# A change to a kernel

A Trainium2 kernel in raw Bass. Each change is traced through the code before it is run; then its result is given, and at the end why.

## The inputs

From the reference program:

~~~python
D_MODEL = 1024
BATCH = 1
SEQ = 1024
DEPTH = 1
DEC_BATCH = 8
DEC_SEQ = 4
PAST_LEN = 4096
PAGE_SIZE = 128
N_HEADS = 16
HEAD_DIM = 64
N_KV_HEADS = 4
GROUP = N_HEADS // N_KV_HEADS
WINDOW = 128
ATTN_BLOCK = 128
ROPE_THETA = 10000.0
Q_W = N_HEADS * HEAD_DIM
KV_W = N_KV_HEADS * HEAD_DIM
D_CONV = 1024
CONV_WIDTH = 3
PEER_HEADS = 8
N_KEYS = 128
N_EXPERTS = N_KEYS * N_KEYS
PEER_TOPK = 16
PEER_QDIM = 256
PEER_HALF = PEER_QDIM // 2
PEER_BLOCK = 128
IN_SIZES = (Q_W, KV_W, KV_W, D_CONV, D_CONV, D_CONV, D_MODEL, D_MODEL)
D_IN = Q_W + 2 * KV_W + 3 * D_CONV + 2 * D_MODEL
EPS = 1e-6
NEG = -1e30
kernel_name = 'hybrid_swa_shortconv_peer_adaln_step'
_drawn_inputs = setup_inputs
def setup_inputs(seed: int = 0) -> dict:
    key = jax.random.key(seed)
    ks = jax.random.split(key, 24)
    f = jnp.float32
    nrm = lambda k, shp, s: jax.random.normal(k, shp, f) * s
    return {
        'x_prompt': nrm(ks[0], (BATCH, SEQ, D_MODEL), 1.0),
        'x_sample': nrm(ks[1], (DEC_BATCH, DEC_SEQ, D_MODEL), 1.0),
        'c_prompt': nrm(ks[2], (BATCH, D_MODEL), 1.0),
        'c_sample': nrm(ks[3], (DEC_BATCH, D_MODEL), 1.0),
        'cache_win_k': nrm(ks[4], (DEPTH, DEC_BATCH, WINDOW, N_KV_HEADS, HEAD_DIM), 1.0),
        'cache_win_v': nrm(ks[5], (DEPTH, DEC_BATCH, WINDOW, N_KV_HEADS, HEAD_DIM), 1.0),
        'state_conv': nrm(ks[6], (DEPTH, DEC_BATCH, CONV_WIDTH - 1, D_CONV), 0.5),
        'w_ada': nrm(ks[7], (DEPTH, D_MODEL, 6 * D_MODEL), 0.5 * D_MODEL ** -0.5),
        'b_ada': nrm(ks[8], (DEPTH, 6 * D_MODEL), 0.01),
        'norm1': 1.0 + nrm(ks[9], (DEPTH, D_MODEL), 0.02),
        'w_in': nrm(ks[10], (DEPTH, D_MODEL, D_IN), D_MODEL ** -0.5),
        'q_norm': 1.0 + nrm(ks[11], (DEPTH, HEAD_DIM), 0.02),
        'k_norm': 1.0 + nrm(ks[12], (DEPTH, HEAD_DIM), 0.02),
        'attn_sinks': nrm(ks[13], (DEPTH, N_HEADS), 0.5),
        'conv_w': nrm(ks[14], (DEPTH, CONV_WIDTH, D_CONV), CONV_WIDTH ** -0.5),
        'w_attn_o': nrm(ks[15], (DEPTH, Q_W, D_MODEL), Q_W ** -0.5),
        'w_conv_o': nrm(ks[16], (DEPTH, D_CONV, D_MODEL), D_CONV ** -0.5),
        'w_out': nrm(ks[17], (DEPTH, D_MODEL, D_MODEL), D_MODEL ** -0.5),
        'norm2': 1.0 + nrm(ks[18], (DEPTH, D_MODEL), 0.02),
        'w_peer_q': nrm(ks[19], (DEPTH, D_MODEL, PEER_HEADS * PEER_QDIM), D_MODEL ** -0.5),
        'peer_sub_keys': nrm(ks[20], (DEPTH, PEER_HEADS, 2, N_KEYS, PEER_HALF), PEER_HALF ** -0.5),
        'peer_u': nrm(ks[21], (DEPTH, N_EXPERTS, D_MODEL), D_MODEL ** -0.5),
        'peer_v': nrm(ks[22], (DEPTH, N_EXPERTS, D_MODEL), PEER_HEADS ** -0.5),
    }
def setup_inputs(seed=0):
    import zlib
    import numpy as np
    out = dict(_drawn_inputs(seed))
    spreads = {}
    factors = {'b_ada': 3.142, 'q_norm': 8.0, 'k_norm': 3.129, 'attn_sinks': 64.0, 'norm2': 6.605}
    for name, (base, spread) in spreads.items():
        noise = np.random.default_rng([zlib.crc32(name.encode()), seed]).standard_normal(out[name].shape)
        drawn = base * np.exp(spread * noise) if base else spread * noise
        out[name] = __import__('jax').numpy.asarray(drawn.astype(out[name].dtype))
    for name, factor in factors.items():
        out[name] = (out[name] * factor).astype(out[name].dtype)
    return out
~~~

## The kernel

This version passes the check below. Parts that the changes do not touch are left out, as marked.

~~~python
from contextlib import ExitStack
import numpy as np
import concourse.bass as bass
from concourse import mybir
ALU = mybir.AluOpType
ACT = mybir.ActivationFunctionType
F32 = mybir.dt.float32
F32R = mybir.dt.float32r
U32 = mybir.dt.uint32
AX = mybir.AxisListType.X
P = 128
D = 1024
DK = D // P
SEQ = 1024
DEC_B, DEC_T = 8, 4
NS = DEC_B * DEC_T
T = SEQ + NS
NT = SEQ // P
PAST = 4096
NH, NKV, HD = 16, 4, 64
GRP = NH // NKV
NQK = NH + NKV
WIN = 128
KVW = NKV * HD
QKVW = NH * HD + 2 * KVW
QKW = NQK * HD
CB = T // 3
PH, TOPK, NKEYS, PHALF = 8, 16, 128, 128
# ... lines 29 to 36 left out
def hold(eng, sem, value):
    eng.wait_ge(sem, value)
    if not isinstance(value, int):
        eng.nop(nofuse=True)
class Steps:
    def __init__(self, eng, sem, base=0, own=False):
        self.eng, self.sem, self.base, self.n, self.own = eng, sem, base, 0, own
    def did(self, ins):
        self.n += 1
        return ins.then_inc(self.sem, 1)
    def wait(self):
        if self.own:
            hold(self.eng, self.sem, self.base + self.n)
        else:
            self.eng.wait_ge(self.sem, self.base + self.n)
def bc(ap, shape):
    return ap.to_broadcast(shape)
def tile_cols(i):
    return bass.ds(i * P, P) if not isinstance(i, int) else slice(i * P, i * P + P)
def tile_rows(i, rows):
    if isinstance(i, int):
        return slice(i * P, i * P + rows)
    return bass.ds(i * P, rows)
class Memory:
    def __init__(self, nc, ctx):
        self.nc, self.ctx, self.nums = nc, ctx, []
    def sb(self, name, shape, dt=F32):
        return self.ctx.enter_context(self.nc.sbuf_tensor(name, shape, dt))
    def ps(self, name, shape):
        return self.ctx.enter_context(self.nc.psum_tensor(name, shape, F32))
# ... lines 67 to 70 left out
def mods_stage(nc, d, ident, hT, attnT):
    with ExitStack() as ctx:
        m = Memory(nc, ctx)
        NR = 1 + DEC_B
        RW = 4
# ... lines 76 to 80 left out
        early, late = hT.rearrange("p k n -> p (k n)"), attnT.rearrange("p k n -> p (k n)")
# ... lines 82 to 86 left out
        acc = [m.ps(f"acc{b}", [P, 512]) for b in range(2)]
        total = [m.ps(f"total{b}", [NS, 512]) for b in range(2)]
# ... lines 89 to 113 left out
        def _(act):
            act.wait_ge(c_loaded, 16)
            nc.scalar.activation(cth[:], cT[:], ACT.Tanh, scale=0.5).then_inc(c_tanh, 1)
            for n in range(NMOD):
# ... lines 118 to 120 left out
                nc.scalar.activation(parts[n % 2][:], acc[n % 2][:], ACT.Copy).then_inc(parts_ready, 1)
        @block.vector
        def _(dve):
# ... lines 124 to 126 left out
            nc.vector.scalar_tensor_tensor(now, cth[:], 1.0, cT[:], ALU.add, ALU.mult).then_inc(silu_step, 1)
# ... lines 128 to 130 left out
            for n in range(NMOD):
                cols = slice(n * 512, (n + 1) * 512)
                dve.wait_ge(summed, n + 1)
                nc.vector.tensor_tensor(mod[:, cols], total[n % 2][0:NR, :], bias[:, cols], ALU.add).then_inc(mod_added, 1)
            dve.wait_ge(mod_added, NMOD)
            for s, first in ((0, D), (1, 4 * D)):
                part = mod[:, first:first + D]
                nc.vector.scalar_tensor_tensor(part, part, 1.0, norms[:, s, :], ALU.add, ALU.mult).then_inc(mods_ready, 1)
        @block.tensor
        def _(pe):
            pe.wait_ge(silu_ready, 1)
            pe.wait_ge(rows_loaded, 48)
            def products(n):
# ... lines 144 to 146 left out
                for k in range(DK):
                    at = NS * (k % 4)
                    mm = nc.tensor.matmul(acc[n % 2][at:at + NS, :], csil[:, k, :], w[n % RW][:, k, :], start=(k < 4), stop=(k >= 4))
                mm.then_inc(acc_ready, 1)
# ... lines 151 to 161 left out
def qkv_attn_stage(nc, d, ident, w_qkv, hT, attnT, qk_s, v_s):
    with ExitStack() as ctx:
# ... lines 164 to 169 left out
        gain = m.sb("gain", [P, QKW])
        cos = m.sb("cos", [P, HD])
        sin = m.sb("sin", [P, HD])
        mask = m.sb("mask", [P, 2, 2 * P])
        sinks = m.sb("sinks", [P, NH])
        half = m.sb("neg_half", [P, NQK])
        ss = m.sb("ss", [P, 1])
        rs = m.sb("rs", [P, 1])
# ... lines 178 to 191 stand in the diff
        es = m.sb("exp_sink", [P, NH])
# ... lines 193 to 204 stand in the diff
        x_squared, rms_step, rms_ready, h_step, h_ready = s("x_squared"), s("rms_step"), s("rms_ready"), s("h_step"), s("h_ready")
        psT_full, psT_free = s("psT_full"), s("psT_free")
        hT_copied = s("hT_copied")
        qkv_mult, qkv_moved = s("qkv_mult"), s("qkv_moved")
# ... lines 209 to 233 stand in the diff
        def xrows(i, rows):
            return d["x"][tile_rows(i, rows), :]
        @block.sync
        def _(sp):
            sp.dma_start(x[:], xrows(0, P)).then_inc(x_loaded, 16)
            sp.dma_start(g1[:], d["modrows"][0:1, D:2 * D].partition_broadcast(P).rearrange("p a n -> p (a n)")).then_inc(rows_loaded, 16)
            sp.dma_start(sh1[:], d["modrows"][0:1, 0:D].partition_broadcast(P).rearrange("p a n -> p (a n)")).then_inc(rows_loaded, 16)
            sp.dma_start(gain[:], d["gain"].partition_broadcast(P)).then_inc(rows_loaded, 16)
            sp.dma_start(sinks[:], d["sinks"].partition_broadcast(P)).then_inc(rows_loaded, 16)
            sp.dma_start(mask[:], d["mask"]).then_inc(rows_loaded, 16)
            def load_tables(i, rows):
                if later(i):
                    sp.wait_ge(roped, i)
# ... lines 247 to 251 left out
            for c in range(3):
                cols = slice(c * 512, (c + 1) * 512)
# ... lines 254 to 257 left out
            def step(i, rows1, rows2, rows3):
                if rows3 == NS:
                    sp.wait_ge(h_ready, NT)
                    for dst, col in ((g1, D), (sh1, 0)):
                        for b in range(DEC_B):
                            sp.dma_start(dst[b * DEC_T:(b + 1) * DEC_T, :],
                                         d["modrows"][1 + b:2 + b, col:col + D].partition_broadcast(DEC_T).rearrange("p a n -> p (a n)")
                                         ).then_inc(rows_loaded, 16)
# ... lines 266 to 274 stand in the diff
        @block.scalar
        def _(act):
            act.wait_ge(consts, 3)
            def square_x(i, rows):
                act.wait_ge(x_loaded, 16 * (i + 1))
                if later(i):
                    act.wait_ge(psT_full, use_h(i - 1))
                nc.scalar.activation(h[0:rows, :], x[0:rows, :], ACT.Square, accum_out=ss[0:rows, :]).then_inc(x_squared, 1)
            def move_T(dst, src, use):
                act.wait_ge(psT_full, use)
                nc.scalar.activation(dst, src, ACT.Copy).then_inc(psT_free, 1)
            def move_h(i, rows):
                if later(i):
                    act.wait_ge(qkv_mult, 3 * i)
                    act.wait_ge(hT_copied, i)
                move_T(hTc[:, :, 0:rows], psT[:, :, 0:rows], use_h(i))
            def move_qkv(i, c, rows):
                act.wait_ge(qkv_mult, 3 * i + c + 1)
                if c == 0 and later(i):
                    act.wait_ge(qkv_read, i)
                    act.wait_ge(v_kept, i)
                nc.scalar.activation(qkv[0:rows, c * 512:(c + 1) * 512], psQ[c % 2][0:rows, :], ACT.Copy).then_inc(qkv_moved, 1)
            def square_qk(i, rows):
                act.wait_ge(qkv_moved, 3 * (i + 1))
                if later(i):
                    act.wait_ge(roped, i)
# ... lines 301 to 306 stand in the diff
                                         accum_out=rsum[:, hd:hd + 1]).then_inc(exps, 1)
                nc.scalar.activation(es[:, g * GRP:(g + 1) * GRP], ds_[:, g * GRP:(g + 1) * GRP], ACT.Exp).then_inc(exps, 1)
            for i in range(2):
                square_x(i, P)
                move_h(i, P)
                for c in range(3):
# ... lines 313 to 344 stand in the diff
            nc.gpsimd.memset(kband[:], 0.0).then_inc(consts, 1)
            nc.gpsimd.memset(vband[:], 0.0).then_inc(consts, 1)
            hold(pool, consts, 3)
            def rms(i, rows):
                hold(pool, x_squared, i + 1)
                if later(i):
                    hold(pool, h_ready, i)
                nc.gpsimd.tensor_scalar(rs[0:rows, :], ss[0:rows, :], 1.0 / D, EPS, ALU.mult, ALU.add).then_inc(rms_step, 1)
                hold(pool, rms_step, i + 1)
                nc.gpsimd.tensor_tensor(rs[0:rows, :], rs[0:rows, :], half[0:rows, 0:1], ALU.pow).then_inc(rms_ready, 1)
            def copy_hT(i, rows):
                hold(pool, psT_free, use_h(i))
                cols = slice(SEQ, T) if rows == NS else tile_cols(i)
                nc.gpsimd.tensor_copy(hT[:, :, cols], hTc[:, :, 0:rows]).then_inc(hT_copied, 1)
            def head_rms_of(i, rows):
                hold(pool, qk_summed, i + 1)
                nc.gpsimd.tensor_scalar(rsh[0:rows, :], ssh[0:rows, :], 1.0 / HD, EPS, ALU.mult, ALU.add).then_inc(head_rms_step, 1)
                hold(pool, head_rms_step, i + 1)
                nc.gpsimd.tensor_tensor(rsh[0:rows, :], rsh[0:rows, :], half[0:rows, :], ALU.pow).then_inc(head_rms, 1)
            def keep_v(i, rows):
                hold(pool, qkv_moved, 3 * (i + 1))
                if later(i):
                    hold(pool, v_placed, i)
                nc.gpsimd.tensor_copy(v_next[0:rows, :] if rows == P else v_s[:], qkv[0:rows, QKW:QKVW]).then_inc(v_kept, 1)
            def place_v(i):
                hold(pool, v_kept, i + 1)
                nc.gpsimd.tensor_copy(vband[:, 1, :], v_next[:]).then_inc(v_placed, 1)
# ... lines 372 to 378 stand in the diff
            copy_hT(0, P)
            keep_v(0, P)
            place_v(0)
            head_rms_of(0, P)
            rms(1, P)
            copy_hT(1, P)
            keep_v(1, P)
            rms(2, P)
            def step(i, rows1, rows2, rows3):
                head_rms_of(i + 1, rows1)
                if rows2:
                    copy_hT(i + 2, rows2)
                if rows3:
                    rms(i + 3, rows3)
                shift_band(i)
# ... lines 394 to 400 stand in the diff
            dve.wait_ge(consts, 3)
            heads = lambda t, r: t[r, 0:QKW].rearrange("p (n e) -> p n e", e=HD)
            def make_h(i, rows):
                if rows == NS:
                    dve.wait_ge(rows_loaded, 80 + 32 * DEC_B)
                dve.wait_ge(rms_ready, i + 1)
                nc.vector.scalar_tensor_tensor(h[0:rows, :], x[0:rows, :], rs[0:rows, :], g1[0:rows, :], ALU.mult, ALU.mult).then_inc(h_step, 1)
                dve.wait_ge(h_step, i + 1)
                nc.vector.tensor_tensor(h[0:rows, :], h[0:rows, :], sh1[0:rows, :], ALU.add).then_inc(h_ready, 1)
            def sum_squares(i, rows):
                r = slice(0, rows)
                dve.wait_ge(qk_squared, i + 1)
                if later(i):
                    dve.wait_ge(head_rms, i)
                nc.vector.tensor_reduce(ssh[r, :], heads(sq, r), AX, ALU.add).then_inc(qk_summed, 1)
            def norm_heads(i, rows):
                r = slice(0, rows)
                dve.wait_ge(head_rms, i + 1)
                dve.wait_ge(qk_summed, i + 1)
                nc.vector.tensor_tensor(heads(sq, r), heads(qkv, r), bc(rsh[r, :].unsqueeze(2), [rows, NQK, HD]), ALU.mult).then_inc(qkv_read, 1)
                dve.wait_ge(qkv_read, i + 1)
# ... lines 422 to 428 stand in the diff
                H2 = HD // 2
                st.did(nc.vector.tensor_tensor(heads(rot, r)[:, :, 0:H2], heads(sq, r)[:, :, H2:HD], tab(sin[r, 0:H2]), ALU.mult))
                st.did(nc.vector.tensor_tensor(heads(rot, r)[:, :, H2:HD], heads(sq, r)[:, :, 0:H2], tab(sin[r, H2:HD]), ALU.mult))
                st.wait()
# ... lines 433 to 468 stand in the diff
            make_h(1, P)
# ... lines 470 to 493 stand in the diff
            def turn_h(i, rows):
                pe.wait_ge(h_ready, i + 1)
                turn([h[0:rows, k * P:(k + 1) * P] for k in range(DK)], use_h(i), P, rows)
            def project(i, q, rows):
                c, at = q // 4, 2 * (q % 4)
                if at == 0:
                    if not later(i):
                        pe.wait_ge(qkv_loaded[c], 16)
                    pe.wait_ge(psT_free, use_h(i))
                    if c == 0 and later(i):
# ... lines 504 to 506 left out
                for k in (at, at + 1):
                    mm = nc.tensor.matmul(psQ[c % 2][0:rows, :], hTc[:, k, 0:rows], w_qkv[:, k, c * 512:(c + 1) * 512],
                                          start=(k == 0), stop=(k == DK - 1))
                if at + 2 == DK:
                    mm.then_inc(qkv_mult, 1)
# ... lines 512 to 533 stand in the diff
                turn_h(i, P)
                for q in range(12):
                    project(i, q, P)
            def step(i, rows1, rows2, rows3):
                u = use_q(i)
                parts = iter(range(12))
                def fill(n):
                    for _ in range(n if rows2 else 0):
                        project(i + 2, next(parts), rows2)
# ... lines 543 to 576 stand in the diff
    KN = WIN + DEC_T
    with ExitStack() as ctx:
        m = Memory(nc, ctx)
        kc = m.sb("k_cache", [P, DEC_B, KVW])
        vc = m.sb("v_cache", [P, DEC_B, KVW])
        vn = m.sb("v_new", [DEC_T, DEC_B, KVW])
        mask = m.sb("mask_s", [R, KN])
        sinks = m.sb("sinks_s", [R, NKV])
        qT = m.sb("qT_s", [HD, DEC_B, NKV, GRP, DEC_T])
        kn = m.sb("k_new_T", [HD, NKV, NS])
        kT = [m.sb(f"k_cache_T{b}", [HD, NKV, WIN]) for b in range(2)]
        S = m.sb("S_s", [R, DEC_B, NKV, KN])
        mx, ds_, es, den, rden = (m.sb(n, [R, DEC_B, NKV]) for n in ("mx_s", "ds_s", "es_s", "den_s", "rden_s"))
        PT = [m.sb(f"PT_s{b}", [P, NKV, R]) for b in range(2)]
        PN = [m.sb(f"PN_s{b}", [DEC_T, NKV, R]) for b in range(2)]
        psA = m.ps("psA", [P, NH, NS])
        psK = m.ps("psK", [P, NKV, WIN])
        psS = m.ps("psS_s", [P, NKV, 256])
        psP = m.ps("psP", [P, NKV, R])
        psN = m.ps("psN", [P, NKV, R])
        psO = m.ps("psO_s", [P, NKV, R])
# ... lines 598 to 601 left out
        soft, shifted, exped, probs = s("soft_s"), s("shifted_s"), s("exped_s"), s("probs_s")
# ... lines 603 to 605 left out
        def _(sp):
# ... lines 607 to 609 left out
            sp.dma_start(sinks[:], d["sinks_s"]).then_inc(cache_loaded, 16)
            for n in range(2):
                w.load(sp, n, n)
            for b in range(DEC_B):
                rows = slice(b * DEC_T, (b + 1) * DEC_T)
                sp.dma_start(d["win_v_s"][b, WIN - DEC_T:WIN, :], v_s[rows, :]).then_inc(new_stored, 16)
                sp.dma_start(d["win_k_s"][b, WIN - DEC_T:WIN, :], qk_s[rows, NH * HD:QKW]).then_inc(new_stored, 16)
# ... lines 617 to 621 left out
        def _(pool):
            nc.gpsimd.tensor_copy(h_hi, hT).then_inc(d["h_split"], 1)
            hold(pool, d["h_split"], 1)
            nc.gpsimd.tensor_tensor(h_lo, hT, h_hi.bitcast(F32), ALU.subtract).then_inc(d["h_split"], 1)
        @block.scalar
        def _(act):
            def exps(b):
                act.wait_ge(shifted, 2 * (b + 1))
                nc.scalar.activation(S[:, b], S[:, b], ACT.Exp).then_inc(exped, 1)
                nc.scalar.activation(es[:, b], ds_[:, b], ACT.Exp).then_inc(exped, 1)
            act.wait_ge(q_turned, 1)
            for g in range(NKV):
                nc.scalar.activation(qT[:, :, g, :, :].rearrange("p b h t -> p h b t"),
                                     psA[0:HD, g * GRP:(g + 1) * GRP, :].rearrange("p h (b t) -> p h b t", t=DEC_T), ACT.Copy).then_inc(q_moved, 1)
            act.wait_ge(kn_turned, 1)
            nc.scalar.activation(kn[:], psK[0:HD, :, 0:NS], ACT.Copy).then_inc(k_moved, 1)
            for b in range(DEC_B):
# ... lines 639 to 641 left out
                nc.scalar.activation(kT[b % 2][:], psK[0:HD, :, :], ACT.Copy).then_inc(k_moved, 1)
                if b:
                    exps(b - 1)
            exps(DEC_B - 1)
            for b in range(DEC_B):
# ... lines 647 to 649 left out
                nc.scalar.activation(PT[b % 2][:], psP[:], ACT.Copy).then_inc(p_moved, 1)
                nc.scalar.activation(PN[b % 2][:], psN[0:DEC_T], ACT.Copy).then_inc(p_moved, 1)
        @block.vector
        def _(dve):
            dve.wait_ge(cache_loaded, 64)
            wide = lambda t, b, n: bc(t[:, b].unsqueeze(2), [R, NKV, n])
            st = Steps(dve, soft)
            def shift(b):
                dve.wait_ge(scores, b + 1)
                nc.vector.scalar_tensor_tensor(S[:, b], psS[0:R, :, 0:KN], SCALE, bc(mask[:].unsqueeze(1), [R, NKV, KN]), ALU.mult, ALU.add).then_inc(scores_moved, 1)
                dve.wait_ge(scores_moved, b + 1)
                st.did(nc.vector.tensor_reduce(mx[:, b], S[:, b], AX, ALU.max))
                st.wait()
                st.did(nc.vector.tensor_tensor(mx[:, b], mx[:, b], sinks[:], ALU.max))
                st.wait()
                nc.vector.tensor_tensor(S[:, b], S[:, b], wide(mx, b, KN), ALU.subtract).then_inc(shifted, 1)
                nc.vector.tensor_tensor(ds_[:, b], sinks[:], mx[:, b], ALU.subtract).then_inc(shifted, 1)
            def normalise(b):
                dve.wait_ge(exped, 2 * (b + 1))
                st.did(nc.vector.tensor_reduce(den[:, b], S[:, b], AX, ALU.add))
                st.wait()
                st.did(nc.vector.tensor_tensor(den[:, b], den[:, b], es[:, b], ALU.add))
                st.wait()
                st.did(nc.vector.reciprocal(rden[:, b], den[:, b]))
                st.wait()
                nc.vector.tensor_tensor(S[:, b], S[:, b], wide(rden, b, KN), ALU.mult).then_inc(probs, 1)
            for b in range(DEC_B):
                shift(b)
                if b:
                    normalise(b - 1)
            normalise(DEC_B - 1)
            for b in range(DEC_B):
                dve.wait_ge(weighed, b + 1)
                for par in range(2):
                    src = psO[0:HD].rearrange("p g (k e t) -> p g k e t", e=2, t=DEC_T)[:, :, :, par, :]
                    dst = attnT[par * HD:(par + 1) * HD, :, SEQ + b * DEC_T:SEQ + (b + 1) * DEC_T].rearrange("p (g k) t -> p g k t", k=GRP // 2)
                    nc.vector.tensor_copy(dst, src).then_inc(out_moved, 1)
        @block.tensor
        def _(pe):
            for n in range(NH):
                mm = nc.tensor.transpose(psA[0:HD, n, :], qk_s[:, n * HD:(n + 1) * HD], ident[0:NS, 0:NS])
            mm.then_inc(q_turned, 1)
            for n in range(NKV):
                mm = nc.tensor.transpose(psK[0:HD, n, 0:NS], qk_s[:, (NH + n) * HD:(NH + n + 1) * HD], ident[0:NS, 0:NS])
            mm.then_inc(kn_turned, 1)
            pe.wait_ge(cache_loaded, 64)
            pe.wait_ge(q_moved, NKV)
            for b in range(DEC_B):
                pe.wait_ge(k_moved, b + 1)
                for g in range(NKV):
                    mm = nc.tensor.transpose(psK[0:HD, g, :], kc[:, b, g * HD:(g + 1) * HD], ident[:, :])
                mm.then_inc(k_turned, 1)
# ... lines 702 to 704 left out
                for g in range(NKV):
                    q = qT[:, b, g].rearrange("p h t -> p (h t)")
                    nc.tensor.matmul(psS[0:R, g, 0:WIN], q, kT[b % 2][:, g, :], start=True, stop=True)
                    mm = nc.tensor.matmul(psS[0:R, g, WIN:KN], q, kn[:, g, b * DEC_T:(b + 1) * DEC_T], start=True, stop=True)
                mm.then_inc(scores, 1)
            pe.wait_ge(v_new_loaded, 16)
            for b in range(DEC_B):
                pe.wait_ge(probs, b + 1)
                if b:
                    pe.wait_ge(p_moved, 2 * b)
                for g in range(NKV):
                    nc.tensor.transpose(psP[:, g, :], S[:, b, g, 0:WIN], ident[0:R, 0:R])
                    mm = nc.tensor.transpose(psN[0:DEC_T, g, :], S[:, b, g, WIN:KN], ident[0:R, 0:R])
                mm.then_inc(p_turned, 1)
# ... lines 719 to 721 left out
                for g in range(NKV):
                    nc.tensor.matmul(psO[0:HD, g, :], vc[:, b, g * HD:(g + 1) * HD], PT[b % 2][:, g, :], start=True, stop=False)
                    mm = nc.tensor.matmul(psO[0:HD, g, :], vn[:, b, g * HD:(g + 1) * HD], PN[b % 2][:, g, :], start=False, stop=True)
                mm.then_inc(weighed, 1)
class Weights:
# ... lines 727 to 738 left out
    def split_hi(self, nc, act, n, q, turn):
        act.wait_ge(self.loaded[q], 16 * (turn + 1))
        if not (isinstance(n, int) and n < 2):
            act.wait_ge(self.block_done, 3 * (n - 1))
        nc.scalar.activation(self.hi[q][:], self.raw[q][:], ACT.Copy).then_inc(self.hi_ready, 1)
    def split_lo(self, nc, dve, n, q):
        dve.wait_ge(self.hi_ready, n + 1)
        nc.vector.tensor_tensor(self.lo[q][:], self.raw[q][:], self.hi[q][:].bitcast(F32), ALU.subtract).then_inc(self.lo_ready, 1)
    def multiply(self, nc, out, q, hi, lo, cols):
        passes = [(self.hi[q], hi), (self.hi[q], lo), (self.lo[q], hi)]
        for k in range(DK):
            for n, (w, x) in enumerate(passes):
                mm = nc.tensor.matmul(out, w[:, k, :], x[:, k, cols], start=(k == 0 and n == 0), stop=(k == DK - 1 and n == 2))
        mm.then_inc(self.block_done, 1)
def pairs(eng, body, chunks=DK):
# ... lines 754 to 764 left out
def conv_stage(nc, d, h_hi, h_lo, yT, w, over_sems):
    with ExitStack() as ctx:
# ... lines 767 to 830 left out
        def _(act):
            w.split_hi(nc, act, 0, 0, 0)
            def chunk(c, b, i):
                first = isinstance(c, int) and c == 0
                for p in range(CONV_PARTS):
# ... lines 836 to 839 left out
                    for j in range(3):
                        if p == 0:
# ... lines 842 to 844 left out
                            nc.scalar.activation(csb[:, BLOCK_COLS[j]], bank(b, p, j)[:, 0:CB], ACT.Copy).then_inc(c_moved, 1)
# ... lines 846 to 863 left out
        def _(dve):
# ... lines 865 to 867 left out
            def chunk(c, b, i):
# ... lines 869 to 878 left out
                for j in range(3):
# ... lines 880 to 883 left out
                    ins = nc.vector.tensor_tensor(u[b][:, 2 + j * CB:2 + j * CB + width], xp[:, 0:width], cg[:, 0:width], ALU.mult)
                    if j == 2:
                        st.did(ins)
                        ins = nc.vector.tensor_tensor(us[b][:, :, 2:2 + DEC_T], xp[:, TAIL:CB].rearrange("p (b t) -> p b t", t=DEC_T),
# ... lines 888 to 911 left out
def merge_stage(nc, d, full, hi, lo, w, w_out):
    with ExitStack() as ctx:
# ... lines 914 to 962 left out
        def _(act):
            def split(p):
                for j in range(3):
                    nc.scalar.activation(hi[p][:, :, BLOCK_COLS[j]], full[p][:, :, BLOCK_COLS[j]], ACT.Copy).then_inc(src_hi[p], 1)
            def turn(c, i, p):
                n = CONV_UNITS + 2 * c + p + 1
                w.split_hi(nc, act, n, 1 - p, (CONV_UNITS // 2) + c + p)
# ... lines 970 to 978 left out
        def _(dve):
            def split(p):
                for j in range(3):
                    dve.wait_ge(src_hi[p], j + 1)
                    cols = BLOCK_COLS[j]
                    nc.vector.tensor_tensor(lo[p][:, :, cols], full[p][:, :, cols], hi[p][:, :, cols].bitcast(F32), ALU.subtract).then_inc(src_lo[p], 1)
            def chunk(c, b, i, first=False, last=False):
# ... lines 986 to 993 left out
                for j in range(3):
                    cols = BLOCK_COLS[j]
                    dve.wait_ge(w.block_done, done(c, 0, j))
                    nc.vector.scalar_tensor_tensor(out[b][:, cols], th[0][:, cols], 1.0, banks[0][j][:, 0:CB], ALU.add, ALU.mult).then_inc(gated[0], 1)
# ... lines 998 to 1000 left out
                for j in range(3):
                    cols = BLOCK_COLS[j]
                    dve.wait_ge(w.block_done, done(c, 1, j))
                    nc.vector.scalar_tensor_tensor(th[1][:, cols], th[1][:, cols], 1.0, banks[1][j][:, 0:CB], ALU.add, ALU.mult).then_inc(gated[1], 1)
                    dve.wait_ge(gated[1], 3 * c + j + 1)
                    nc.vector.tensor_tensor(out[b][:, cols], out[b][:, cols], th[1][:, cols], ALU.add).then_inc(merged, 1)
# ... lines 1007 to 1013 left out
def residual_stage(nc, d, ident, w, w_pq):
    with ExitStack() as ctx:
# ... lines 1016 to 1025 left out
        half = m.sb("neg_half2", [P, 1])
        psY = [m.ps(f"psY{b}", [P, D]) for b in range(2)]
        psT = m.ps("psT2", [P, DK, P])
# ... lines 1029 to 1080 left out
        def _(pe):
            pe.wait_ge(d["w_out_loaded"], 16)
            pe.wait_ge(half_set, 1)
            def mult(i, b, rows, k):
# ... lines 1085 to 1087 left out
                for c in range(2):
                    for kk in range(DK):
                        mm = nc.tensor.matmul(psY[b][0:rows, c * 512:(c + 1) * 512], mT[b][:, kk, 0:rows], w[:, kk, c * 512:(c + 1) * 512],
                                              start=(kk == 0), stop=(kk == DK - 1))
                mm.then_inc(y_mult, 1)
            def turn(i, b, rows):
                pe.wait_ge(h2_ready, i + 1)
                if not early(i, 1):
                    pe.wait_ge(h2T_ready, i)
                for kk in range(DK):
                    mm = nc.tensor.transpose(psT[:, kk, 0:rows], h2[b][0:rows, kk * P:(kk + 1) * P], ident[0:rows, 0:rows])
                mm.then_inc(turned, 1)
            def pair(k, last):
# ... lines 1101 to 1157 left out
def peer_stage(nc, d, ident, w):
    with ExitStack() as ctx:
        m = Memory(nc, ctx)
        R = 11
        G = 4
        PICKS = PH * TOPK
        KT = PH * (NT + 1)
        QT = P // G
# ... lines 1166 to 1178 left out
        sq = [m.sb(f"squares{b}", [P, G]) for b in range(2)]
# ... lines 1180 to 1184 left out
        qT = m.sb("qT_p", [P, 2, P])
# ... lines 1186 to 1194 left out
        pair = m.sb("pair_halves", [P, 2, TOPK], U32)
# ... lines 1196 to 1198 left out
        nmax, esum, rsum = m.sb("neg_best", [P, 1]), m.sb("exp_sum", [P, 1]), m.sb("exp_rsum", [P, 1])
# ... lines 1200 to 1203 left out
        psq, psT = bank_q[:, 0:2, :].rearrange("p a n -> p (a n)"), bank_q[:, 2:4, :]
# ... lines 1205 to 1220 left out
        HALF = D // 2
# ... lines 1222 to 1225 left out
        def cols_of(q):
            step = NS if q < QT * NT else NS // G
# ... lines 1228 to 1356 left out
        def _(pe):
            pe.wait_ge(w_loaded, 16)
            pe.wait_ge(small_loaded, 32)
            def query(k, part):
# ... lines 1361 to 1366 left out
                for c in (2 * part, 2 * part + 1):
                    mm = nc.tensor.matmul(psq[r, :], h2T[:, c, r], w[:, c, h * 2 * PHALF:(h + 1) * 2 * PHALF], start=(c == 0), stop=(c == DK - 1))
                if part == 3:
                    mm.then_inc(q_mult, 1)
            def turn_query(k):
                r = slice(0, rows_of(k))
                pe.wait_ge(q_moved, k + 1)
                for p in range(2):
                    mm = nc.tensor.transpose(psT[:, p, r], q_sb[r, p * P:(p + 1) * P], ident[r, r])
                mm.then_inc(q_turned, 1)
            def score(k):
# ... lines 1378 to 1384 left out
                for p in range(2):
                    mm = nc.tensor.matmul(pss[r, p, :], qT[:, p, r], keys[:, 2 * h + p, :], start=True, stop=True)
# ... lines 1387 to 1396 left out
            def spread_h2(q, i):
# ... lines 1398 to 1403 left out
                for c in range(2):
                    at = NS * ((i + 2 * c) % G)
                    col = at + n % NS
                    mm = nc.tensor.matmul(psB[g % 2][:, c * HALF:(c + 1) * HALF], bc(ident[at:at + NS, col:col + 1], [NS, P]),
                                          h2[t % 2][at:at + NS, c * HALF:(c + 1) * HALF], start=True, stop=True)
                mm.then_inc(h2_spread, 1)
            def sum_quad(q):
# ... lines 1411 to 1415 left out
                for c in range(2):
                    for i in range(G):
                        mm = nc.tensor.matmul(acc[NS * i:NS * i + NS, c * HALF:(c + 1) * HALF], spread[q % 4][:, i, :],
# ... lines 1419 to 1561 left out
def build(nc, ins, outs):
# ... lines 1563 to 1572 left out
    with ExitStack() as whole:
        def sb(ctx, name, shape):
            return ctx.enter_context(nc.sbuf_tensor(name, shape, F32))
# ... lines 1576 to 1582 left out
        hT, attnT = (wide[:, n, :].rearrange("p (k n) -> p k n", k=DK) for n in range(2))
# ... lines 1584 to 1608 left out
def _constants():
    half = HD // 2
# ... lines 1611 to 1625 left out
def _layout(a):
# ... lines 1627 to 1631 left out
    return dict(
# ... lines 1633 to 1639 left out
        sinks=a["attn_sinks"][0],
# ... lines 1641 to 1653 left out
def kernel(**inputs):
# ... lines 1655 to 1659 left out
    ins = {n: nc.dram_tensor(f"in_{n}", v.shape, F32, kind="ExternalInput").ap() for n, v in arrays.items()}
# ... lines 1661 to 1672 left out
~~~

## The check

Each version is built for the chip and then run in the instruction-level simulator with its race detector on. The run must end, and the outputs must be finite and agree with the reference within bounds. A version can fail by a data race, a semaphore race, a deadlock, NaN or inf, wrong values, a read of memory that it has not written, or a refusal by the build. The simulator fills memory that was never written with NaN and refuses most reads of bytes that still belong to an earlier tile. The race detector takes semaphore waits and drains, with what follows from them, as order. Queue order serves between TensorE's matmuls and transposes, except in the row-tile case below; on another engine it does not order a compute instruction's write after an earlier compute instruction's read, whatever the distance. It also counts as data races, when nothing orders them, two engines on one PSUM bank and 32-partition quadrant, reads included; two matmuls from different row tiles of one tiling mode into one bank and quadrant; and two Pool instructions in which different Q7 cores both read or both write the same 16 partitions, the cores being counted from each operand's start partition. A wait on an engine's compute instruction covers its earlier compute instructions. Most reads of SBUF or PSUM bytes last written under another tensor's name are refused, padding included.

## Change 1, to the kernel above

~~~diff
--- before.py
+++ after.py
@@ -178,14 +178,14 @@
         qkv = m.sb("qkv", [P, QKVW])
         sq = m.sb("sq", [P, QKW])
         rot = m.sb("rot", [P, QKW])
-        qk = m.sb("qk", [P, QKW])
+        qk = m.sb("qk_k_twice", [P, NH * HD + 2 * KVW])
         ssh = m.sb("ssh", [P, NQK])
         rsh = m.sb("rsh", [P, NQK])
-        qT = m.sb("qT", [HD, NH, P])
-        kband = m.sb("kband", [HD, NKV, 2, P])
+        qT = m.sb("qT", [P, NH // 2, P])
+        kband = m.sb("kband", [P, NKV, 2, P])
         vband = m.sb("vband", [P, 2, KVW])
         S = [m.sb(f"S{b}", [P, GRP, 2 * P]) for b in range(2)]
-        PT = m.sb("PT", [P, GRP, 2, P])
+        PT = [m.sb(f"PT{b}", [P, GRP, 2, P]) for b in range(2)]
         mx = m.sb("mx", [P, NH])
         nm = m.sb("nm", [P, NH])
         ds_ = m.sb("sink_minus_max", [P, NH])
@@ -193,12 +193,11 @@
         rsum = m.sb("rsum", [P, NH])
         den = m.sb("den", [P, NH])
         rden = m.sb("rden", [P, NH])
-        attn = m.sb("attn", [P, D])
         v_next = m.sb("v_next", [P, KVW])
         psT = m.ps("psT", [P, 8, P])
         psQ = [m.ps(f"psQ{b}", [P, 512]) for b in range(2)]
         psS = m.ps("psS", [P, GRP, 2 * P])
-        psO = m.ps("psO", [P, NH, HD])
+        psO = [m.ps(f"psO{b}", [P, GRP, P]) for b in range(2)]
         s = m.sem
         rows_loaded, rope_loaded, x_loaded = s("bc_rows_loaded"), s("rope_loaded"), s("x_loaded")
         consts, gained = s("consts_set"), s("gained")
@@ -209,25 +208,24 @@
         qk_squared, qk_summed, head_rms_step, head_rms = s("qk_squared"), s("qk_summed"), s("head_rms_step"), s("head_rms")
         rope_step, roped, v_placed, band_shifted = s("rope_step"), s("roped"), s("v_placed"), s("band_shifted")
         scores, scores_moved, soft_step, max_ready, exps = s("scores"), s("scores_moved"), s("soft_step"), s("max_ready"), s("exps")
-        pv_done, attn_ready, den_ready = s("pv_done"), s("attn_ready"), s("den_ready")
+        pv_done, attn_moved, den_step, probs = s("pv_done"), s("attn_moved"), s("den_step"), s("probs")
         kv_stored = s("kv_stored")
         qkv_loaded = [s(f"w_qkv_loaded{c}") for c in range(3)]
         qkv_read, v_kept = s("qkv_read"), s("v_kept")
-        UT = 9
+        UT = 7
         LAST = NT - 1
-        def later(i, n=1):
-            return not isinstance(i, int) or i >= n
+        PAIRS = NKV // 2
+        def later(i):
+            return i >= 1
         def use_h(i):
-            return i + 1 if isinstance(i, int) and i < 2 else 2 + UT * (i - 2) + 1
+            return i + 1 if i < 2 else 2 + UT * (i - 2) + 1
         def use_q(i):
-            return 2 + UT * i + (0 if isinstance(i, int) and i == LAST else 1)
+            return 2 + UT * i + (0 if i == LAST else 1)
         def use_probs(i, g):
-            return use_q(i) + 3 + g + 1
-        def steps(eng, step):
-            step(0, P, P, P)
-            with eng.Fori(1, NT - 3) as i:
-                step(i, P, P, P)
-            step(NT - 3, P, P, NS)
+            return use_q(i) + 2 + g + 1
+        def steps(step):
+            for i in range(NT - 2):
+                step(i, P, P, NS if i == NT - 3 else P)
             step(NT - 2, P, NS, None)
             step(LAST, NS, None, None)
         block = ctx.enter_context(nc.Block())
@@ -266,9 +264,9 @@
                 if rows3:
                     load_x(i + 3, rows3)
                 load_tables(i + 1, rows1)
-            steps(sp, step)
+            steps(step)
             sp.wait_ge(roped, NT)
-            sp.dma_start(d["win_k_p"], qk[:, NH * HD:QKW]).then_inc(kv_stored, 16)
+            sp.dma_start(d["win_k_p"].rearrange("p (g e) -> p g e", e=HD), qk[:, NH * HD:].rearrange("p (g c e) -> p g c e", c=2, e=HD)[:, :, 0, :]).then_inc(kv_stored, 16)
             sp.wait_ge(v_placed, NT)
             sp.dma_start(d["win_v_p"], vband[:, 1, :]).then_inc(kv_stored, 16)
             sp.wait_ge(kv_stored, 32)
@@ -301,6 +299,8 @@
                 nc.scalar.activation(sq[0:rows, :], qkv[0:rows, 0:QKW], ACT.Square).then_inc(qk_squared, 1)
             def exp_group(i, g):
                 act.wait_ge(max_ready, NKV * i + g + 1)
+                if g == 0 and later(i):
+                    act.wait_ge(den_step, 2 * NKV * i)
                 for j in range(GRP):
                     hd = g * GRP + j
                     nc.scalar.activation(S[g % 2][:, j, :], S[g % 2][:, j, :], ACT.Exp, bias=nm[:, hd:hd + 1],
@@ -313,32 +313,47 @@
                     move_qkv(i, c, P)
                 square_qk(i, P)
             square_x(2, P)
+            def move_attn(i, pair):
+                act.wait_ge(pv_done, PAIRS * i + pair + 1)
+                for c in range(2):
+                    g = 2 * pair + c
+                    for par in range(2):
+                        nc.scalar.activation(attnT[par * HD:(par + 1) * HD, 2 * g:2 * g + 2, tile_cols(i)],
+                                             psO[pair][c * HD:(c + 1) * HD, 2 * par:2 * par + 2, :], ACT.Copy).then_inc(attn_moved, 1)
+            def move_probs(i, g):
+                if g >= 2 or later(i):
+                    act.wait_ge(pv_done, PAIRS * i + g // 2)
+                move_T(PT[g % 2][:], psT[:, :, :].rearrange("p (j b) q -> p j b q", b=2), use_probs(i, g))
             def step(i, rows1, rows2, rows3):
                 u = use_q(i)
                 if rows2:
                     move_h(i + 2, rows2)
                 if later(i):
                     act.wait_ge(scores, NKV * i)
-                move_T(qT[:, 0:8, :], psT[0:HD, :, :], u + 1)
-                move_T(qT[:, 8:16, :], psT[0:HD, :, :], u + 2)
+                move_T(qT[:], psT[:, :, :], u + 1)
                 if later(i):
                     act.wait_ge(band_shifted, 2 * i)
-                move_T(kband[:, :, 1, :], psT[0:HD, 0:NKV, :], u + 3)
+                move_T(kband[:, :, 1, :], psT[:, 0:NKV, :], u + 2)
                 if rows2:
                     move_qkv(i + 2, 0, rows2)
+                exp_group(i, 0)
                 if rows3:
                     square_x(i + 3, rows3)
-                for g in range(NKV):
-                    exp_group(i, g)
-                    if g or later(i):
-                        act.wait_ge(pv_done, NKV * i + g)
-                    move_T(PT[:], psT[:, :, :].rearrange("p (j b) q -> p j b q", b=2), use_probs(i, g))
-                    if g in (0, 2) and rows2:
-                        move_qkv(i + 2, 1 + g // 2, rows2)
-                move_T(attnT[:, :, tile_cols(i)], psT[:, :, :], use_probs(i, NKV))
+                exp_group(i, 1)
                 if rows2:
+                    move_qkv(i + 2, 1, rows2)
+                move_probs(i, 0)
+                exp_group(i, 2)
+                move_probs(i, 1)
+                exp_group(i, 3)
+                move_attn(i, 0)
+                move_probs(i, 2)
+                if rows2:
+                    move_qkv(i + 2, 2, rows2)
                     square_qk(i + 2, rows2)
-            steps(act, step)
+                move_probs(i, 3)
+                move_attn(i, 1)
+            steps(step)
         @block.gpsimd
         def _(pool):
             nc.gpsimd.memset(half[:], -0.5).then_inc(consts, 1)
@@ -372,7 +387,7 @@
             def shift_band(i):
                 hold(pool, scores, NKV * (i + 1))
                 nc.gpsimd.tensor_copy(kband[:, :, 0, :], kband[:, :, 1, :]).then_inc(band_shifted, 1)
-                hold(pool, pv_done, NKV * (i + 1))
+                hold(pool, pv_done, PAIRS * (i + 1))
                 nc.gpsimd.tensor_copy(vband[:, 0, :], vband[:, 1, :]).then_inc(band_shifted, 1)
                 hold(pool, band_shifted, 2 * (i + 1))
             rms(0, P)
@@ -394,7 +409,7 @@
                 if rows1 == P:
                     place_v(i + 1)
                     keep_v(i + 2, rows2)
-            steps(pool, step)
+            steps(step)
         @block.vector
         def _(dve):
             dve.wait_ge(rows_loaded, 80)
@@ -422,7 +437,7 @@
                 nc.vector.tensor_tensor(sq[r, :], sq[r, :], gain[r, :], ALU.mult).then_inc(gained, 1)
             def rope(i, rows, out):
                 r = slice(0, rows)
-                st = Steps(dve, rope_step, base=3 * i)
+                st = Steps(dve, rope_step, base=4 * i)
                 dve.wait_ge(rope_loaded, 32 * (i + 1))
                 dve.wait_ge(gained, i + 1)
                 tab = lambda t: bc(t.unsqueeze(1), [rows, NQK, t.shape[1]])
@@ -433,36 +448,44 @@
                 st.did(nc.vector.tensor_tensor(heads(sq, r), heads(sq, r), tab(cos[r, :]), ALU.mult))
                 st.wait()
                 if later(i):
-                    dve.wait_ge(psT_full, 2 + UT * (i - 1) + 4)
-                nc.vector.tensor_tensor(out[r, :], sq[r, :], rot[r, :], ALU.add).then_inc(roped, 1)
+                    dve.wait_ge(psT_full, use_q(i - 1) + 2)
+                if rows == NS:
+                    nc.vector.tensor_tensor(out[r, :], sq[r, :], rot[r, :], ALU.add).then_inc(roped, 1)
+                else:
+                    QW = NH * HD
+                    twice = lambda x: bc(x[r, QW:QKW].rearrange("p (g e) -> p g e", e=HD).unsqueeze(2), [rows, NKV, 2, HD])
+                    st.did(nc.vector.tensor_tensor(out[r, 0:QW], sq[r, 0:QW], rot[r, 0:QW], ALU.add))
+                    nc.vector.tensor_tensor(out[r, QW:].rearrange("p (g c e) -> p g c e", c=2, e=HD), twice(sq), twice(rot), ALU.add).then_inc(roped, 1)
             def soft_group(i, g):
                 st = Steps(dve, soft_step, base=(NKV * i + g) * 3)
                 hs = slice(g * GRP, (g + 1) * GRP)
                 which = 1 if later(i) else 0
+                sink = sinks[:, hs].rearrange("p (a b) -> p b a", b=2)
+                slots = lambda x: x[:, hs].rearrange("p (b a) -> p b a", b=2)
                 dve.wait_ge(scores, NKV * i + g + 1)
                 if g >= 2 or later(i):
-                    dve.wait_ge(psT_full, use_probs(i, g - 2) if g >= 2 else 2 + UT * (i - 1) + 4 + (g + 2) + 1)
+                    dve.wait_ge(psT_full, use_probs(i, g - 2) if g >= 2 else use_probs(i - 1, g + 2))
                 nc.vector.scalar_tensor_tensor(S[g % 2][:], psS[:], SCALE, bc(mask[:, which, :].unsqueeze(1), [P, GRP, 2 * P]),
                                                ALU.mult, ALU.add).then_inc(scores_moved, 1)
                 dve.wait_ge(scores_moved, NKV * i + g + 1)
                 if g == 0 and later(i):
-                    dve.wait_ge(attn_ready, i)
+                    dve.wait_ge(exps, NKV * (GRP + 1) * i)
                 st.did(nc.vector.tensor_reduce(mx[:, hs], S[g % 2][:], AX, ALU.max))
                 st.wait()
-                st.did(nc.vector.tensor_tensor(mx[:, hs], mx[:, hs], sinks[:, hs], ALU.max))
+                st.did(nc.vector.tensor_tensor(slots(mx), slots(mx), sink, ALU.max))
                 st.wait()
                 st.did(nc.vector.tensor_scalar(nm[:, hs], mx[:, hs], -1.0, None, ALU.mult))
                 st.wait()
-                nc.vector.tensor_tensor(ds_[:, hs], sinks[:, hs], mx[:, hs], ALU.subtract).then_inc(max_ready, 1)
-            def normalise(i):
-                dve.wait_ge(exps, NKV * (GRP + 1) * (i + 1))
-                nc.vector.tensor_tensor(den[:], rsum[:], es[:], ALU.add).then_inc(den_ready, 1)
-                dve.wait_ge(den_ready, 2 * i + 1)
-                nc.vector.reciprocal(rden[:], den[:]).then_inc(den_ready, 1)
-                dve.wait_ge(den_ready, 2 * i + 2)
-                dve.wait_ge(pv_done, NKV * (i + 1))
-                nc.vector.tensor_tensor(attn[:, :].rearrange("p (n e) -> p n e", e=HD), psO[:],
-                                        bc(rden[:].unsqueeze(2), [P, NH, HD]), ALU.mult).then_inc(attn_ready, 1)
+                nc.vector.tensor_tensor(slots(ds_), sink, slots(mx), ALU.subtract).then_inc(max_ready, 1)
+            def normalise(i, g):
+                n = NKV * i + g
+                hs = slice(g * GRP, (g + 1) * GRP)
+                dve.wait_ge(exps, (GRP + 1) * (n + 1))
+                nc.vector.tensor_tensor(den[:, hs], rsum[:, hs], es[:, hs], ALU.add).then_inc(den_step, 1)
+                dve.wait_ge(den_step, 2 * n + 1)
+                nc.vector.reciprocal(rden[:, hs], den[:, hs]).then_inc(den_step, 1)
+                dve.wait_ge(den_step, 2 * n + 2)
+                nc.vector.tensor_tensor(S[g % 2][:], S[g % 2][:], bc(rden[:, hs].unsqueeze(2), [P, GRP, 2 * P]), ALU.mult).then_inc(probs, 1)
             make_h(0, P)
             sum_squares(0, P)
             norm_heads(0, P)
@@ -470,24 +493,27 @@
             rope(0, P, qk)
             make_h(2, P)
             def step(i, rows1, rows2, rows3):
-                sum_squares(i + 1, rows1)
-                norm_heads(i + 1, rows1)
                 soft_group(i, 0)
                 soft_group(i, 1)
+                sum_squares(i + 1, rows1)
+                normalise(i, 0)
+                norm_heads(i + 1, rows1)
                 soft_group(i, 2)
+                normalise(i, 1)
+                soft_group(i, 3)
+                normalise(i, 2)
                 if rows3:
                     make_h(i + 3, rows3)
-                soft_group(i, 3)
+                normalise(i, 3)
                 rope(i + 1, rows1, qk if rows1 == P else qk_s)
-                normalise(i)
-            steps(dve, step)
+            steps(step)
         @block.tensor
         def _(pe):
             pe.wait_ge(d["ident_loaded"], 16)
             pe.wait_ge(consts, 3)
             def turn(srcs, use, width=P, rows=P):
-                if not (isinstance(use, int) and use == 1):
-                    hold(pe, psT_free, use - 1)
+                if use > 1:
+                    pe.wait_ge(psT_free, use - 1)
                 for j, src in enumerate(srcs):
                     mm = nc.tensor.transpose(psT[0:width, j, 0:rows], src, ident[0:rows, 0:rows])
                 mm.then_inc(psT_full, 1)
@@ -512,22 +538,25 @@
             def score(i, g):
                 if g or later(i):
                     pe.wait_ge(scores_moved, NKV * i + g)
-                pe.wait_ge(psT_free, use_q(i) + 3)
-                for j in range(GRP):
-                    mm = nc.tensor.matmul(psS[:, j, :], qT[:, g * GRP + j, :], kband[:, g, :, :].rearrange("p b n -> p (b n)"), start=True, stop=True)
+                pe.wait_ge(psT_free, use_q(i) + 2)
+                for a in range(GRP // 2):
+                    for b in range(2):
+                        half = slice(b * HD, (b + 1) * HD)
+                        mm = nc.tensor.matmul(psS[:, 2 * b + a, :], qT[half, 2 * g + a, :], kband[half, g, :, :].rearrange("p b n -> p (b n)"), start=True, stop=True)
                 mm.then_inc(scores, 1)
             def turn_probs(i, g):
-                pe.wait_ge(exps, (GRP + 1) * (NKV * i + g + 1))
+                pe.wait_ge(probs, NKV * i + g + 1)
                 turn([S[g % 2][:, j, b * P:(b + 1) * P] for j in range(GRP) for b in range(2)], use_probs(i, g))
-            def weigh(i, g):
-                pe.wait_ge(psT_free, use_probs(i, g))
+            def weigh(i, pair):
+                pe.wait_ge(psT_free, use_probs(i, 2 * pair + 1))
                 pe.wait_ge(v_placed, i + 1)
                 if later(i):
-                    pe.wait_ge(attn_ready, i)
+                    pe.wait_ge(attn_moved, 4 * (PAIRS * (i - 1) + pair + 1))
                     pe.wait_ge(band_shifted, 2 * i)
-                for j in range(GRP):
-                    for b in range(2):
-                        mm = nc.tensor.matmul(psO[:, g * GRP + j, :], PT[:, j, b, :], vband[:, b, g * HD:(g + 1) * HD],
+                for b in range(2):
+                    for c in range(2):
+                        g = 2 * pair + c
+                        mm = nc.tensor.matmul(psO[pair][c * HD:(c + 1) * HD], vband[:, b, g * HD:(g + 1) * HD], PT[c][:, :, b, :],
                                               start=(b == 0), stop=(b == 1))
                 mm.then_inc(pv_done, 1)
             for i in range(2):
@@ -543,34 +572,27 @@
                 if rows2:
                     turn_h(i + 2, rows2)
                 pe.wait_ge(roped, i + 1)
-                turn([qk[:, n * HD:(n + 1) * HD] for n in range(0, 8)], u + 1, HD)
+                turn([qk[:, n * P:(n + 1) * P] for n in range(0, 8)], u + 1)
                 fill(1)
-                turn([qk[:, n * HD:(n + 1) * HD] for n in range(8, 16)], u + 2, HD)
-                fill(1)
-                turn([qk[:, n * HD:(n + 1) * HD] for n in range(16, 20)], u + 3, HD)
+                turn([qk[:, n * P:(n + 1) * P] for n in range(8, 12)], u + 2)
                 fill(2)
                 score(i, 0)
                 fill(2)
                 score(i, 1)
-                fill(1)
+                fill(2)
                 turn_probs(i, 0)
-                fill(1)
-                weigh(i, 0)
                 score(i, 2)
-                fill(1)
+                fill(2)
                 turn_probs(i, 1)
                 fill(1)
-                weigh(i, 1)
                 score(i, 3)
+                weigh(i, 0)
                 fill(1)
                 turn_probs(i, 2)
                 fill(1)
-                weigh(i, 2)
                 turn_probs(i, 3)
-                weigh(i, 3)
-                pe.wait_ge(attn_ready, i + 1)
-                turn([attn[:, k * P:(k + 1) * P] for k in range(DK)], use_probs(i, NKV))
-            steps(pe, step)
+                weigh(i, 1)
+            steps(step)
         return m.nums
 def sample_stage(nc, d, ident, qk_s, v_s, attnT, w, hT, h_hi, h_lo):
     R = GRP * DEC_T
~~~

### Trace

1. Hunks in order.
   - Buffers: `qk` becomes 1536 columns wide; `qT` becomes [128, 8, 128]; `kband` spans 128 partitions; there are two `PT`; `attn` is gone; `psO` becomes two [128, 4, 128] tensors.
   - Semaphores: `attn_moved`, `den_step` and `probs` replace `attn_ready` and `den_ready`. `UT` goes from 9 to 7, with new use formulas, and `steps` is unrolled.
   - SP: a strided `win_k_p` store.
   - ACT: a new order of moves and exps, plus `move_attn` and `move_probs`.
   - Pool: `pv_done` counts pairs.
   - DVE: `rope` writes K twice, the sinks are permuted, `normalise(i, g)` acts on S, and the order of the step changes.
   - PE: two-row-tile `score`, paired `weigh`, new interleaving.

2. Space. PSUM holds `psT` 4 KiB (2 banks), `psQ` 2 banks, `psS` 4 KiB (2 banks) and `psO` 2 x 2 KiB (2 banks), 8 in all. SBUF changes by +1 KiB (`qk`), -4 KiB (`qT`), +4 KiB (`PT`) and -4 KiB (`attn`), so it shrinks.

3. Do the head indices agree? `turn` of `qk[:, n * P:(n + 1) * P]` puts head 2n on partitions 0-63 and head 2n+1 on 64-127. `score` writes slot 2b+a from `qT[half, 2 * g + a, :]`, which is head 4g+2a+b. `sink` rearranged "(a b) -> b a" gives `sinks[4g+2a+b]` at slot 2b+a. `move_attn` sends slots 2par and 2par+1 to chunks 2g and 2g+1 at half par, which are the same heads. Blocks 8 to 11 of `qk` hold each K group twice, so both halves of `kband` carry it. The indices agree.

4. Do the row tiles of `score` share a bank? A slot is 256 fp32, 1 KiB. Half b=0 writes slots 0 and 1 (bank 0 of `psS`), half b=1 writes slots 2 and 3 (bank 1). Different row tiles never meet in one bank.

5. Do `weigh`'s two open groups clear each other? They write partitions 0-63 and 64-127 of one bank. The Trainium skill's PSUM page says `first_mm` clears the bank only over the quadrants written, so c=1's start leaves c=0's bits alone. The free size is 4 x 128 = 512, one bank.

6. psT use numbers. Tile 0: h(2)=3, q=4, k=5, probs 6 to 9. Tile 1: `use_h(3)` = 2+7+1 = 10, the next number. Tile 6: h(8)=45, q=46, k=47, probs 48 to 51. Tile 7: `use_q(7)` = 51, so q=52, k=53. ACT's `move_T` calls come in the same order: h, q, k, probs 0, 1, 2, 3. The numbering is consistent.

7. `rope` counters. A full tile makes three earlier `did` calls plus one new one, matching `base=4 * i`; the last tile makes 3 from base 32. The second K write carries `roped`, and a wait on it covers the Q write before it. The new operand has three free dims with a zero step; the 3-D layout named on the Trainium skill's page on DVE operands and state can hold that.

8. Reuse of `rsum` and `es`: `exp_group` at g=0 waits for `den_step` 8i, which covers all adds of the previous tile. `mx` and `nm` are covered by `exps` 20i. `rden` is rewritten after `soft_group(i, 1)` has waited for `use_probs(i - 1, 3)`, which follows every `probs` of the previous tile. `PT` is guarded by `pv_done` 2i or 2i+1, and `psO` by `attn_moved` 4(2(i-1)+pair+1), with four increments per move. These close.

9. Does the new interleaving progress on its first trip, i=0? Before the loop DVE runs `norm_heads(0, P)` only, so `qkv_read` is 1. The increment stands in `norm_heads`, on the first multiply: `.then_inc(qkv_read, 1)`, once per tile.

   PE turns h(2), q and k, fills parts 0 to 2, runs `score(0, 0)`, then parts 3 and 4. Part 3 ends c=0 and raises `qkv_mult` to 7.

   ACT passes `move_h(2)`, the `qT` move and the `kband` move, then reaches `move_qkv(i + 2, 0, rows2)`, that is `move_qkv(2, 0, P)`. It waits for `qkv_mult` 7, which arrives. Then `if c == 0 and later(i): act.wait_ge(qkv_read, i)` asks for `qkv_read` >= 2, which means `norm_heads(1)` must have run. Only after this does the ACT stream contain `exp_group(i, 0)`.

10. Where is `norm_heads(1)` on DVE? In the new step it follows `soft_group(i, 0)`, `soft_group(i, 1)`, `sum_squares(i + 1, rows1)` and `normalise(i, 0)`. `soft_group(0, 0)` needs `scores` 1, and `soft_group(0, 1)` needs `scores` 2, which PE can give after `scores_moved` 1. `sum_squares(1)` needs `qk_squared` 2, made by ACT before the loop. Then `normalise(0, 0)` executes `dve.wait_ge(exps, (GRP + 1) * (n + 1))` = 5.

    Those five increments come from `exp_group(0, 0)`, which stands behind ACT's blocked wait.

11. Could something else raise either semaphore? In the printed code `exps` is incremented only in `exp_group`, and `qkv_read` only in `norm_heads`. No earlier `exp_group` exists for tile 0; the pre-loop ACT code holds `square_x`, `move_h`, `move_qkv` and `square_qk`. The old DVE step began with `sum_squares(i + 1, rows1)` and `norm_heads(i + 1, rows1)`, neither needing this tile's exps, so the same ACT wait was met. The reorder put `normalise(i, 0)` in front of it. The cycle is closed: ACT waits for DVE's `norm_heads(1)`, which sits behind DVE's wait for ACT's exps.

12. What do the others do? PE gets to `turn_probs(0, 0)`, needing `probs` 1 from the same blocked `normalise(0, 0)`. Pool stops in `shift_band(0)` waiting for `scores` 4. No engine can break the cycle. ACT's `v_kept` 2 comes from Pool before the loop and plays no part.

13. Remaining places. The `win_k_p` store reads copy c=0 of each group after `roped` 8, while tile 8 writes `qk_s`. Hidden lines could call `later` with a second argument, which cannot be seen and is not relied on.

14. Forecast: the new indices, banks and reuse guards hold. At tile 0 ACT stays at `qkv_read` >= 2 with the value 1, and DVE stays at `exps` >= 5 with the value 0. This depends on no timing, and no race found earlier would come before it. The expected result is a deadlock.

Verdict before the run: it deadlocks (chance of passing: 3 in 100).

### Result

The version deadlocked.

~~~text
DeadlockException: Deadlock detected!
simulate(): machine quiescent with 8 timeline(s) still parked — deadlock:
  Core 0: DVE waits for ACT, ACT waits for DVE.
  The program has branches, so an instruction said to be still to come may never run.
  Core 0: DVE is stuck at I-1224 (TensorTensor, kernel.py:484): exps (Sem147) is 0 and must be >= 5. ACT I-453 (Activation, kernel.py:306) would add 1, but comes 2 instructions after I-450, where ACT is stuck; 159 more instructions would add to it.
  Core 0: ACT is stuck at I-450 (EventSemaphore, just before kernel.py:294): qkv_read (Sem156) is 1 and must be >= 2. DVE I-1231 (TensorTensor, kernel.py:435) would add 1, but comes 4 instructions after I-1224, where DVE is stuck; 7 more instructions would add to it.
  Core 0: PE is stuck at I-2054 (EventSemaphore, just before kernel.py:518): probs (Sem151) is 0 and must be >= 1. DVE I-1228 (TensorTensor, kernel.py:488) would add 1, but comes 2 instructions after I-1224, where DVE is stuck; 31 more instructions would add to it.
  Core 0: PL is stuck at I-1024 (EventSemaphore, just before kernel.py:367): x_squared (Sem125) is 3 and must be >= 4. ACT I-460 (Activation, kernel.py:280) would add 1, but comes 8 instructions after I-450, where ACT is stuck; 5 more instructions would add to it.
  Core 0: SP is stuck at I-352 (DMACopy, kernel.py:249): h_ready (Sem129) is 3 and must be >= 4. DVE I-1271 (TensorTensor, kernel.py:424) would add 1, but comes 25 instructions after I-1224, where DVE is stuck; 5 more instructions would add to
~~~

## Trying a fix

Steps 9 to 11 found it: DVE holds at `exps` 0 of 5 in `normalise(0, 0)`, ACT at `qkv_read` 1 of 2. The repair must run `norm_heads(i + 1, rows1)` before that wait; swapping two DVE lines keeps ACT's new order.

~~~diff
--- before.py
+++ after.py
@@ -497,6 +497,6 @@
                 soft_group(i, 1)
                 sum_squares(i + 1, rows1)
+                norm_heads(i + 1, rows1)
                 normalise(i, 0)
-                norm_heads(i + 1, rows1)
                 soft_group(i, 2)
                 normalise(i, 1)
~~~

`norm_heads(i + 1)` needs only `head_rms`, which Pool makes from `sum_squares(i + 1)` before it waits for `square_x(i + 3)` or `scores`. ACT can then pass `move_qkv(i + 2, 0, rows2)` and give the exps. No count or buffer changes. The later waits for `probs`, `pv_done` and `roped` appear to close in order. The risk is a left-out guard in `project`, or a second fault in the never-reached `weigh` or `move_attn`. Chance of passing: 88 in 100.

The patched version passed the check.

The run confirms that the swap removes the deadlock and that the check finds no second fault behind it; it was not run on a chip. The patch cures the fault and gives up only the place of `normalise(i, 0)` before `norm_heads(i + 1, rows1)`. The forecast's "needs only `head_rms`" is false: `norm_heads` also has `dve.wait_ge(qk_summed, i + 1)`, which `sum_squares(i + 1, rows1)` meets. Its "must" is too strict as well: moving `exp_group(i, 0)` ahead of `move_qkv(i + 2, 0, rows2)` on ACT would also break this cycle, at the cost of ACT's new order; that was not run.

## Why change 1 failed

The rule comes from the code: a wait cannot be met by an instruction behind another wait in the same cycle. Before the change, `norm_heads(i + 1, rows1)` stood ahead of DVE's only wait for `exps`, in `normalise(i)` at the step's end. The Trainium skill's hang page lists unsatisfiable semaphore waits as a usual cause of hangs. A chip running the failing streams would therefore hang too; that was not run.

The trace in hindsight. The forecast was right. Steps 9 and 10 decided it, and both hold.

Step 12 is false in "Pool stops in `shift_band(0)` waiting for `scores` 4". Pool's step calls `rms(i + 3, rows3)` before `shift_band(i)`, and its `hold(pool, x_squared, i + 1)` needs `x_squared` 4. The value is 3, because `square_x(3)` stands behind ACT's blocked wait. The message puts Pool there. Step 7 speaks of a "second K write", but one instruction writes both copies of K; it is the second of the two output writes and does carry `roped`.

The failing version was built and ran up to the deadlock, which bears out the fit in step 2. Its result does not settle steps 3 to 8. The patched version passes with the same heads, banks and counters, so that simulator run bears them out. Step 13 left open what hidden lines pass to `later`; the patched version passes with those lines too.

To carry over. When software-pipelined calls are reordered on one engine, take the increments of each call that now comes later and check that no wait now ahead of it depends on an instruction that itself stands behind a wait for those increments. Here that meant the first trip's `qkv_read` and `exps` values.
